# A change to a kernel

A Trainium2 kernel in raw Bass. Each change is traced through the code before it is run; then its result is given, and at the end why.

## The inputs

From the reference program:

~~~python
D_MODEL = 1024
BATCH = 1
SEQ = 256
DEPTH = 2
MEM_LEN = 256
N_EVEN = (DEPTH + 1) // 2
N_ODD = DEPTH // 2
EPS = 1e-6
NEG_BIG = -1e30
TINY = 1e-30
HGRN_HEADS = 4
HGRN_DK = 128
HGRN_DV = 128
HGRN_WIDTH = HGRN_HEADS * HGRN_DK
HGRN_CHUNK = 64
CONV_CH = D_MODEL - HGRN_WIDTH
CONV_WIDTH = 31
EVEN_IN = 4 * HGRN_WIDTH + 2 * CONV_CH
DA_HEADS = 8
DA_HEAD_DIM = 64
DA_VDIM = 2 * DA_HEAD_DIM
ODD_IN = 3 * DA_HEADS * 2 * DA_HEAD_DIM
Q_BLOCK = 128
REL_BUCKETS = 32
REL_MAX_DIST = 128
XA_HEADS = 4
XA_HEAD_DIM = D_MODEL // XA_HEADS
N_GROUPS = 4
EXPERTS_PER_GROUP = 4
N_EXPERTS = N_GROUPS * EXPERTS_PER_GROUP
TOP_K = 2
EXPERT_FF = 512
kernel_name = "hybrid_hgrn2_conv_diffattn_hmoe"
_drawn_inputs = setup_inputs
def setup_inputs(seed: int = 0) -> dict:
    key = jax.random.key(seed)
    ks = iter(jax.random.split(key, 40))
    nrm = lambda shape, scale: jax.random.normal(next(ks), shape, jnp.float32) * scale
    gain = lambda shape: 1.0 + nrm(shape, 0.05)
    D = D_MODEL
    return {
        "x": nrm((BATCH, SEQ, D), 1.0),
        "mem": nrm((BATCH, MEM_LEN, D), 1.0),
        "rel_bias": nrm((REL_BUCKETS, DA_HEADS), 0.5),
        "mem_norm_g": gain((D,)),
        "final_norm_g": gain((D,)),
        "hgrn_lb": nrm((N_EVEN, HGRN_WIDTH), 0.5),
        "norm_mix_g": gain((DEPTH, D)),
        "norm_xattn_g": gain((DEPTH, D)),
        "norm_ffn_g": gain((DEPTH, D)),
        "even_w_in": nrm((N_EVEN, D, EVEN_IN), D ** -0.5),
        "even_w_out": nrm((N_EVEN, HGRN_HEADS * HGRN_DV + CONV_CH, D), (HGRN_HEADS * HGRN_DV + CONV_CH) ** -0.5),
        "hgrn_norm_g": gain((N_EVEN, HGRN_DV)),
        "conv_dw": nrm((N_EVEN, CONV_WIDTH, CONV_CH), CONV_WIDTH ** -0.5),
        "conv_db": nrm((N_EVEN, CONV_CH), 0.02),
        "conv_ln_g": gain((N_EVEN, CONV_CH)),
        "conv_ln_b": nrm((N_EVEN, CONV_CH), 0.02),
        "odd_w_qkv": nrm((N_ODD, D, ODD_IN), D ** -0.5),
        "odd_w_out": nrm((N_ODD, DA_HEADS * DA_VDIM, D), (DA_HEADS * DA_VDIM) ** -0.5),
        "lam_q1": nrm((N_ODD, DA_HEAD_DIM), 0.1),
        "lam_k1": nrm((N_ODD, DA_HEAD_DIM), 0.1),
        "lam_q2": nrm((N_ODD, DA_HEAD_DIM), 0.1),
        "lam_k2": nrm((N_ODD, DA_HEAD_DIM), 0.1),
        "subln_g": gain((N_ODD, DA_VDIM)),
        "xa_wq": nrm((DEPTH, D, D), D ** -0.5),
        "xa_wkv": nrm((DEPTH, D, 2 * D), D ** -0.5),
        "xa_wo": nrm((DEPTH, D, D), D ** -0.5),
        "moe_w_grp": nrm((DEPTH, D, N_GROUPS), D ** -0.5),
        "moe_b_grp": nrm((DEPTH, N_GROUPS), 0.01),
        "moe_w_exp": nrm((DEPTH, D, N_EXPERTS), D ** -0.5),
        "moe_b_exp": nrm((DEPTH, N_EXPERTS), 0.01),
        "moe_w1": nrm((DEPTH, N_EXPERTS, D, EXPERT_FF), D ** -0.5),
        "moe_w3": nrm((DEPTH, N_EXPERTS, D, EXPERT_FF), D ** -0.5),
        "moe_w2": nrm((DEPTH, N_EXPERTS, EXPERT_FF, D), EXPERT_FF ** -0.5),
    }
def setup_inputs(seed=0):
    import zlib
    import numpy as np
    out = dict(_drawn_inputs(seed))
    spreads = {}
    factors = {'moe_b_grp': 3.312, 'moe_b_exp': 8.0}
    for name, (base, spread) in spreads.items():
        noise = np.random.default_rng([zlib.crc32(name.encode()), seed]).standard_normal(out[name].shape)
        drawn = base * np.exp(spread * noise) if base else spread * noise
        out[name] = __import__('jax').numpy.asarray(drawn.astype(out[name].dtype))
    for name, factor in factors.items():
        out[name] = (out[name] * factor).astype(out[name].dtype)
    return out
~~~

## The kernel

This version passes the check below. Parts that the changes do not touch are left out, as marked.

~~~python
import math
from contextlib import ExitStack
import numpy as np
import concourse.bass as bass
from concourse import mybir
F32 = mybir.dt.float32
I32 = mybir.dt.int32
R32 = mybir.dt.float32r
ALU = mybir.AluOpType
ACT = mybir.ActivationFunctionType
AX = mybir.AxisListType
P = 128
D, S, M = 1024, 256, 256
KD = D // P
TB = S // P
DEPTH = 2
EPS = 1e-6
# ... lines 18 to 28 left out
HH = 4
# ... lines 30 to 33 left out
RELS = 32
LEVELS = 7
# ... lines 36 to 46 left out
MIXC = (LEVELS + 1) * P + HH * CONVW
EARLY = 256 + DH + BW
def t5_onehot():
    rel = 2 * P - 1 - np.arange(BW)
    n = np.maximum(rel, 0)
    half = RELS // 2
    nf = np.maximum(n, 1).astype(np.float32)
    large = half + (np.log(nf / half) / np.float32(math.log(128 / half)) * half).astype(np.int32)
    bucket = np.where(n < half, n, np.clip(large, 0, RELS - 1))
# ... lines 56 to 60 left out
def shape_constants():
# ... lines 62 to 68 left out
    for lev in range(1, LEVELS + 1):
# ... lines 70 to 74 left out
class Own:
# ... lines 76 to 79 left out
    def inc(self, ins, sem):
        self.n[sem.name] = self.n.get(sem.name, 0) + 1
        ins.then_inc(sem, 1)
        self.last = (sem, self.value(sem))
    def wait(self, back=0):
        self.eng.wait_ge(self.last[0], self.last[1] - back)
# ... lines 86 to 93 left out
def build(nc, a, out):
    ctx = ExitStack()
    with ctx:
# ... lines 97 to 106 left out
        xs = sb("xs", [P, TB, D])
# ... lines 108 to 126 left out
        masks = mixc[:, 0:(LEVELS + 1) * P].rearrange("p (l t) -> p l t", t=P)
        dwT = mixc[:, (LEVELS + 1) * P:].rearrange("p (c j) -> p c j", j=CONVW)
# ... lines 129 to 132 left out
        bn, mv, crt, crs = st[:, 104:116], st[:, 116:120], st[:, 120:122], st[:, 122:124]
# ... lines 134 to 137 left out
        cve = st[:, 138:140]
# ... lines 139 to 155 left out
        qh = carve(3072, [1024])
# ... lines 157 to 159 left out
        upad = carve(7168, [HH, PAD + S])
        cacc = carve(8312, [HH, S])
# ... lines 162 to 166 left out
        scoresT = xs[:, 0, :].rearrange("p (a b) -> p a b", b=P)
        crossT = carve(0, [HH, P])
        oh = carve(9336, [TB, 512])
        ohsq = carve(11384, [TB, 512])
        cnorm = carve(10360, [TB, 512])
        csilu = carve(11384, [HH, S])
# ... lines 173 to 206 left out
        r16 = [carve(7036 + 32 * i, [TB, NE]) for i in range(8)]
        r1 = [carve(7292 + 2 * i, [TB, 1]) for i in range(10)]
        gate = carve(7312, [TB, NE])
        rank = carve(7344, [TB, NE + 2])
        nx = carve(7382, [NE])
        cumx = carve(7414, [NE + 1])
        zeros = carve(7432, [512])
        fgain = carve(7944, [D])
        spare = [nc.alloc_sbuf_tensor_at("spare", [P, UNIT], F32, offset=offsets["kmem"])[:, :],
                 carve(8968, [UNIT])]
        def bank(b):
            return ps[:, b, :]
        def pair(pj):
            b = 2 * (pj % 2)
            return ps[:, b:b + 2, :]
        landed = [sem(f"landed{i}") for i in range(SLOTS)]
        spare_in = [sem(f"spare{i}_in") for i in range(2)]
        names = """x_in mem_in small_in mixc_in early_in t5_stored t5_in
            fgain_in out_done piece_hi piece_lo piece_used hi_ready lo_ready b_ready kt_zero kt_ready proj_done proj_read_act proj_read_dve act_step dve_step upad_zero
# ... lines 226 to 232 stand in the diff
            rl_done rexp_in rexp_ready member_ready rank_done table_ready
            psel_ready g_done hsel_used hsel_ready h_done sil_ready hid_ready t_done hturn_ready pturn_ready scatter_done y_done ysb_ready
            expert_done w13_free y_out
            xp xg xh xH xsil xhid xT xt xY xy xdone xstep""".split()
        q = {n: sem(n) for n in names}
        (x_in, mem_in, small_in, mixc_in, early_in, t5_stored, t5_in,
         fgain_in, out_done, piece_hi, piece_lo, piece_used, hi_ready, lo_ready, b_ready, kt_zero, kt_ready, proj_done, proj_read_act, proj_read_dve, act_step, dve_step, upad_zero,
# ... lines 240 to 246 stand in the diff
         rl_done, rexp_in, rexp_ready, member_ready, rank_done, table_ready,
         psel_ready, g_done, hsel_used, hsel_ready, h_done, sil_ready, hid_ready, t_done, hturn_ready, pturn_ready, scatter_done, y_done, ysb_ready,
         expert_done, w13_free, y_out,
         xp, xg, xh, xH, xsil, xhid, xT, xt, xY, xy, xdone, xstep) = (q[n] for n in names)
        XSTEPS = 4
        def col_unit(w, c, by_row):
            v = w.rearrange("(p k) n -> p k n", k=KD) if by_row else w.rearrange("(k p) n -> p k n", p=P)
            return v[:, :, c * 512:(c + 1) * 512]
        def proj_source(L, u):
            if u < 6:
                if L == 0:
                    return col_unit(a["even_w_in"][0], (5, 4, 1, 0, 2, 3)[u], True)
                return col_unit(a["odd_w_qkv"][0], u, True)
            if u < 10:
                return col_unit(a["xa_wkv"][L], u - 6, True)
            if u < 12:
                return col_unit((a["even_w_out"] if L == 0 else a["odd_w_out"])[0], u - 10, False)
            if u < 14:
                return col_unit(a["xa_wq"][L], u - 12, True)
# ... lines 266 to 304 left out
            return split_at(L, u) * KD + k, hi[:, k % PIECES, :], lo[:, k % PIECES, :]
        def wait_piece_used(eng, L, u, k):
            n, k = split_at(L, u), k - PIECES
            if k < 0:
                n, k = n - 1, k + KD
            if n < 0:
                return
            if k == KD - 1:
                L_, i_ = divmod(n, len(SPLIT))
                eng.wait_ge(proj_done, L_ * PROJ + SPLIT[i_] + 1)
            else:
                eng.wait_ge(piece_used, n * (KD - 1) + k + 1)
        def turn_lo(L, t_):
            return hTlo[t_] if L == 0 and t_ in (T_MIX, T_OUT) else hTlo[2]
        def norm_turn(n):
            return {N_MIX0: (0, T_MIX), N_XA0: (0, T_XA), N_MIX1: (1, T_MIX), N_XA1: (1, T_XA)}.get(n)
        def plain_turns(n):
            return sum(norm_turn(m) is None for m in range(n + 1))
        def halves(b_, lev):
# ... lines 324 to 330 stand in the diff
            sp.dma_start(x[:, :, :], a["x"][0].rearrange("(b p) d -> p b d", p=P)).then_inc(x_in, 16)
            sp.wait_ge(small_in, 16)
            for L in range(DEPTH):
                for u in range(PROJ):
                    if u >= SLOTS:
                        sp.wait_ge(proj_done, L * PROJ + u - SLOTS + 1)
                    elif L > 0:
                        e = NE - 2 + u // EU
                        if u % EU == EU - 1:
                            sp.wait_ge(expert_done, (L - 1) * EX_DONE + e + 2)
                        else:
                            sp.wait_ge(w13_free, (L - 1) * NE + e + 1)
                    s_ = slot(L, u)
                    sp.dma_start(ring[:, s_, :].rearrange("p (k n) -> p k n", k=KD),
                                 proj_source(L, u)).then_inc(landed[s_], 16)
                    if (L, u) == (0, 0):
                        sp.dma_start(norm_buffers(N_MEM)[0], a["mem"][0].rearrange("(b p) d -> p b d", p=P)
                                     ).then_inc(mem_in, 16)
                        sp.dma_start(mixc[:, :], a["mixc"]).then_inc(mixc_in, 16)
                def load_expert(e, j, r):
                    s_ = slot(L, PROJ + EU * j + r)
                    if r < 2:
                        w = a["moe_w1" if r == 0 else "moe_w3"][L]
                        dst, done = (ring[:, s_, :], landed[s_]) if type(e) is not int or e != EXTRA else (spare[r], spare_in[r])
# ... lines 355 to 393 left out
        def _(pool):
# ... lines 395 to 411 left out
            def weigh_k(lev):
# ... lines 413 to 416 left out
                else:
                    pool.wait_ge(lev_done, lev - 1)
                g_.tensor_tensor(halves(Kt[lev % 2], lev)[0], halves(kh, lev)[0], halves(Ebuf[lev % 2], lev)[0],
                                 ALU.mult).then_inc(kt_ready, 1)
            for L in range(DEPTH):
                for u in SPLIT:
# ... lines 423 to 427 left out
                    if (L, u) == (0, 5):
                        for lev in range(1, LEVELS + 2):
# ... lines 430 to 432 left out
                        weigh_k(LEVELS + 1)
        @block.scalar
        def _(act):
# ... lines 436 to 439 left out
            def t5_rows():
                act.wait_ge(t5_row, 1)
                own.inc(s.activation(t5stage, bank(2)[0:DH, 0:BW], ACT.Copy), t5_read)
                own.wait()
                act.dma_start(bias_dram.ap(), t5stage).then_inc(t5_stored, 16)
            def constants():
                act.wait_ge(lb_zero, 1)
                own.inc(s.activation(lbe, lbz, ACT.Exp), lb_exp)
                act.wait_ge(lam_dot, 2)
                own.inc(s.activation(lamexp, lam2, ACT.Exp), lam_exp)
            def norm(n):
                src, dst, _ = norm_buffers(n)
                if n > N_MEM:
                    own.inc(s.activation(tbl, ones[:, 0:1], ACT.Sqrt), act_step)
# ... lines 454 to 456 left out
                own.inc(s.activation(rt, ms, ACT.Sqrt), rt_ready)
# ... lines 458 to 460 left out
            def split(L, u, half):
                for k in range(4 * half, 4 * half + 4):
                    n, hi, _ = piece(L, u, k)
                    if k == 0:
                        act.wait_ge(landed[slot(L, u)], arrival(L, u))
                    wait_piece_used(act, L, u, k)
                    own.inc(s.activation(hi, ring[:, slot(L, u), k * 512:(k + 1) * 512], ACT.Copy), piece_hi)
            def turn_hi(src, b, scale=1.0):
                own.inc(s.activation(hThi[:, 2 * b:2 * b + 2, :], src, ACT.Copy, scale=scale), hi_ready)
            def norm_T(n):
                if norm_turn(n) is not None:
# ... lines 472 to 480 left out
                    own.inc(s.activation(norm_buffers(n)[2][:, k, :], bank(4 + k // 2)[:, (k % 2) * S:(k % 2 + 1) * S],
                                         ACT.Copy, scale=gains[:, n, k:k + 1]), hT_act)
            def read_unit(L, u, dst, func=ACT.Copy):
                act.wait_ge(proj_done, L * PROJ + u + 1)
                own.inc(s.activation(dst, pair(L * PROJ + u), func), proj_read_act)
            def read_unit_T(L, u, dst, func=ACT.Copy):
                act.wait_ge(proj_done, L * PROJ + u + 1)
                own.inc(s.activation(dst, pair(L * PROJ + u).rearrange("p a (f t) -> p (a f) t", f=2), func),
                        proj_read_act)
            def flat(v):
                return v.rearrange("p (a b) -> p a b", a=2)
            def mixer0():
                def level_exp(lev):
                    act.wait_ge(arg_ready, 2 * lev)
                    own.inc(s.activation(Ebuf[lev % 2], Ebuf[lev % 2], ACT.Exp), exp_ready)
                split(0, 0, 1)
                split(0, 1, 0)
                read_unit(0, 0, flat(cacc[:, :, :].rearrange("p a b -> p (a b)")), ACT.Sigmoid)
                norm_T(N_MEM)
# ... lines 500 to 516 stand in the diff
                split(0, 5, 1)
                level_exp(1)
                level_exp(2)
                read_unit(0, 5, gh[:, :, :], ACT.Sigmoid)
                level_exp(3)
                read_unit_T(0, 6, kmem[:, 0:4, :])
                level_exp(4)
                level_exp(5)
                read_unit_T(0, 7, kmem[:, 4:8, :])
                level_exp(6)
                level_exp(7)
                read_unit(0, 8, vmem[:, :, 0:512])
                level_exp(8)
                act.wait_ge(o_done, 1)
                own.inc(s.activation(oh[:, :, :], ps[:, 4:6, :], ACT.Copy), o_read)
                own.wait()
                own.inc(s.activation(ohsq[:, :, :], oh[:, :, :], ACT.Square), o_sq)
# ... lines 534 to 545 stand in the diff
                    own.inc(s.activation(csilu[:, c, :], bank(4 + c // 2)[:, (c % 2) * S:(c % 2 + 1) * S], ACT.Silu,
                                         bias=vecs[:, R_LNB + c:R_LNB + c + 1],
                                         scale=vecs[:, R_LNG + c:R_LNG + c + 1]), cs_ready)
                for b in range(2):
                    act.wait_ge(cs_ready, 2 * b + 2)
                    turn_hi(csilu[:, 2 * b:2 * b + 2, :], 2 + b)
                out_units(0)
            def out_units(L):
                split(L, 10, 1)
                split(L, 11, 0)
                split(L, 11, 1)
                split(L, 12, 0)
            def read_memory(u):
                if u < 8:
                    read_unit_T(1, u, kmem[:, 4 * (u - 6):4 * (u - 5), :])
                else:
                    read_unit(1, u, vmem[:, :, 512 * (u - 8):512 * (u - 7)])
            def mixer1():
                act.wait_ge(t5_stored, 16)
                act.dma_start(biasrev, bass.AP(bias_dram, 0, [[1, P], [BW, DH], [1, 2 * P]])).then_inc(t5_in, 16)
                for u in range(4):
                    split(1, u, 1)
                    split(1, u + 1, 0)
# ... lines 569 to 574 left out
                split(1, 4, 1)
                split(1, 5, 0)
                read_unit(1, 4, vd[:, :, 0:512])
                split(1, 5, 1)
                read_unit(1, 5, vd[:, :, 512:1024])
# ... lines 580 to 600 left out
                split(1, 10, 0)
                act.wait_ge(do_read, DH)
                own.inc(s.activation(odsq, od[:, :, :], ACT.Square), o_sq)
                read_memory(9)
                act.wait_ge(oms_ready, 2)
                own.inc(s.activation(ort, oms, ACT.Sqrt), ort_ready)
# ... lines 607 to 610 left out
            def cross_attention(L):
                split(L, 12, 1)
                split(L, 13, 0)
                read_unit_T(L, 12, qx[:, 0:4, :])
                split(L, 13, 1)
# ... lines 616 to 627 left out
                split(L, 14, 0)
# ... lines 629 to 631 left out
                split(L, 14, 1)
                split(L, 15, 0)
                split(L, 15, 1)
            def moe(L):
# ... lines 636 to 644 left out
                with act.Fori(0, NE // 2) as it:
                    own.enter(it, per)
                    for j in range(2):
                        act.wait_ge(h_done, it * 2 + (L * NE + j + 1))
                        own.inc(s.activation(sil, bank(4)[:, 0:S], ACT.Silu), sil_ready)
# ... lines 650 to 653 left out
                        with act.If(x1 > x0):
                            with act.Fori(x0, x1) as X:
                                act.wait_ge(xH, X + 1)
                                s.activation(silx, bank(4)[:, 0:S], ACT.Silu).then_inc(xsil, 1)
# ... lines 658 to 660 left out
                if L + 1 < DEPTH:
                    split(L + 1, 0, 0)
            norm(N_MIX0)
            norm_T(N_MIX0)
            split(0, 0, 0)
# ... lines 666 to 683 left out
        def _(dve):
            v = nc.vector
            own = Own(dve)
            def step(ins, sem_=None):
                own.inc(ins, dve_step if sem_ is None else sem_)
                own.wait()
            def constants():
                lbv = vecs[:, R_LB:R_LB + 4]
                dve.wait_ge(small_in, 16)
                step(v.tensor_tensor(lbz, lbv, lbv, ALU.subtract), lb_zero)
                dve.wait_ge(early_in, 16)
                for i in range(2):
                    own.inc(v.tensor_tensor_reduce(lamrow[:, 2 * i, :], lamrow[:, 2 * i, :], lamrow[:, 2 * i + 1, :],
                                                   1.0, 0.0, ALU.mult, ALU.add, lam2[:, i:i + 1]), lam_dot)
                dve.wait_ge(lb_exp, 1)
                step(v.reciprocal(lbr, lbe))
                step(v.tensor_tensor(lbp, lbe, lbr, ALU.mult))
                step(v.tensor_tensor(lb, lbp, lbp, ALU.subtract))
                step(v.tensor_scalar(oml, lb, -1.0, 1.0, ALU.mult, ALU.add))
                step(v.tensor_scalar(sub, vecs[:, R_SUB:R_SUB + 1], 1.0 - LAM_INIT, None, ALU.mult))
                dve.wait_ge(lam_exp, 1)
                step(v.tensor_tensor(lamd, lamexp[:, 1:2], lamexp[:, 0:1], ALU.subtract))
                step(v.memset(lamv[:, 0:2], 1.0))
                for i in range(2):
                    step(v.tensor_scalar(lamv[:, 2 + i:3 + i], lamd, LAM_INIT, None, ALU.subtract))
            def norm(n):
                src, dst, _ = norm_buffers(n)
                wait_source(dve, n, 1)
                step(v.tensor_tensor_reduce(dst[:, 1, :], src[:, 1, :], src[:, 1, :], 1.0, 0.0, ALU.mult, ALU.add,
                                            ss[:, 1:2]))
                dve.wait_ge(sq_act, n + 1)
                own.inc(v.tensor_scalar(ms, ss, 1.0 / D, EPS, ALU.mult, ALU.add), ms_ready)
# ... lines 716 to 718 left out
            def turn_lo_part(L, t_, b, src, gain=None, waits=True):
                if waits:
                    dve.wait_ge(hi_ready, 4 * (4 * L + t_) + b + 1)
                for k in range(2):
                    lo, hi = turn_lo(L, t_)[:, 2 * b + k, :], hThi[:, 2 * b + k, :].bitcast(F32)
                    done = lo_ready if k else dve_step
                    if gain is None:
                        own.inc(v.tensor_tensor(lo, src[:, k * S:(k + 1) * S], hi, ALU.subtract), done)
                    else:
                        own.inc(v.scalar_tensor_tensor(out=lo, in0=src[:, k * S:(k + 1) * S], scalar=gain(k), in1=hi,
                                                       op0=ALU.mult, op1=ALU.subtract), done)
            def norm_T(n):
                if norm_turn(n) is not None:
                    for b in range(4):
                        turn_lo_part(*norm_turn(n), b, bank(4 + b), lambda k: gains[:, n, 2 * b + k:2 * b + k + 1])
                    return
                for k in range(4, 8):
                    if k % 2 == 0:
                        dve.wait_ge(tr_done, 4 * n + k // 2 + 1)
                    own.inc(v.tensor_scalar(norm_buffers(n)[2][:, k, :], bank(4 + k // 2)[:, (k % 2) * S:(k % 2 + 1) * S],
                                            gains[:, n, k:k + 1], None, ALU.mult), hT_dve)
                own.wait()
            def add_unit(L, u):
# ... lines 742 to 752 stand in the diff
                wait_read(dve, 0, 2)
                for h in range(HH):
                    own.inc(v.tensor_scalar(fgate[:, h * S:(h + 1) * S], fgate[:, h * S:(h + 1) * S],
                                            oml[:, h:h + 1], lb[:, h:h + 1], ALU.mult, ALU.add), dve_step)
                own.wait()
                step(v.tensor_scalar(lntmp, fgate, 1e-30, LN_SPLIT, ALU.max, ALU.mult))
                own.inc(v.tensor_scalar(logf, fgate, 1.0 / LN_SPLIT, None, ALU.max), dve_step)
                step(v.tensor_scalar(lntmp, lntmp, 1.0, None, ALU.min), f_ready)
                own.inc(v.tensor_scalar(kh, fgate, -1.0, 1.0, ALU.mult, ALU.add), k_ready)
                step(v.memset(scanmask, 1.0))
                step(v.memset(scanmask.rearrange("p (a b) -> p a b", b=P)[:, :, 0:1], 0.0))
                dve.wait_ge(ln_ready, 1)
                step(v.tensor_tensor(logf, logf, lntmp, ALU.add))
                step(v.tensor_tensor_scan(bcum, scanmask, logf, 0.0, ALU.mult, ALU.add), b_ready)
            def mixer0():
                def mul(lev):
                    dve.wait_ge(exp_ready, lev)
                    if lev == 1:
                        wait_read(dve, 0, 3)
                        dve.wait_ge(proj_done, 6)
                        for b_ in Qt:
                            own.inc(v.memset(b_, 0.0), dve_step)
                        own.wait()
                    step(v.tensor_tensor(halves(Qt[lev % 2], lev)[1], halves(qh, lev)[1], halves(Ebuf[lev % 2], lev)[1],
                                         ALU.mult), lev_ready)
                def take(lev):
                    b_ = 4 + 2 * (lev % 2)
                    src = ps[:, b_:b_ + 2, :].rearrange("p a (n t) -> p (a n) t", t=P)
                    mk = masks[:, lev:lev + 1, :].to_broadcast([P, 8, P])
                    dve.wait_ge(lev_done, lev + 1)
                    if lev == 0:
                        step(v.tensor_tensor(scoresT, src, mk, ALU.mult), lev_read)
# ... lines 785 to 791 stand in the diff
                    if j is None:
                        return
                    for c in range(HH):
                        w = dwT[:, c, j:j + 1]
                        if j == 0:
                            ins = v.tensor_scalar(cacc[:, c, :], upad[:, c, 0:S], w, vecs[:, R_DB + c:R_DB + c + 1],
                                                  ALU.mult, ALU.add)
                        else:
                            ins = v.scalar_tensor_tensor(out=cacc[:, c, :], in0=upad[:, c, j:j + S], scalar=w,
                                                         in1=cacc[:, c, :], op0=ALU.mult, op1=ALU.add)
                        own.inc(ins, conv_done if j == CONVW - 1 else dve_step)
                    own.wait()
                constants()
                dve.wait_ge(t5_stored, 16)
                for b_ in Kt:
                    own.inc(v.memset(b_, 0.0), kt_zero)
                wait_read(dve, 0, 1)
                step(v.tensor_tensor(upad[:, :, PAD:], upad[:, :, PAD:], cacc[:, :, :], ALU.mult))
                dve.wait_ge(upad_zero, 1)
                dve.wait_ge(mixc_in, 16)
                for _ in range(TAPS_BEFORE):
                    tap()
                forget()
                for _ in range(TAPS_AFTER):
                    tap()
                mul(1)
                for lev in range(3, LEVELS + 2):
                    take(lev - 3)
                    mul(lev - 1)
                    for _ in range(TAPS_PER_LEVEL):
# ... lines 822 to 844 stand in the diff
                    own.inc(v.tensor_scalar(cnorm[:, b_, :], bank(4 + b_), mv[:, 2 * b_:2 * b_ + 1], crs[:, b_:b_ + 1],
                                            ALU.subtract, ALU.mult), cn_ready)
                for b_ in range(2):
                    turn_lo_part(0, T_OUT, b_, bank(6 + b_), lambda k: vecs[:, R_HG:R_HG + 1])
                for b_ in range(2):
                    turn_lo_part(0, T_OUT, 2 + b_, csilu[:, 2 * b_:2 * b_ + 2, :].rearrange("p a b -> p (a b)"))
                add_unit(0, 10)
                add_unit(0, 11)
            def mixer1():
                def front(j):
                    hp, i = j // 2, j % 2
                    nk = P * (i + 1)
                    dve.wait_ge(dsc_done, j + 1)
                    sc = ps[:, 4:6, :].rearrange("p m (h k) -> p m h k", h=2)
                    for m in range(2):
                        step(v.tensor_tensor(sD[i][:, m, :, 0:nk], sc[:, m, :, 0:nk],
                                             biasd[:, 2 * hp:2 * hp + 2, 2 * P - nk:2 * P], ALU.add), dsc_read)
                    own.inc(v.tensor_reduce(dmx[:, 4 * i:4 * i + 4].rearrange("p (m h) -> p m h", m=2),
                                            sD[i][:, :, :, 0:nk], AX.X, ALU.max, negate=True), dmax_ready)
                def back(j):
# ... lines 865 to 870 left out
                    own.inc(v.tensor_tensor(sD[i][:, 1, :, 0:nk], sD[i][:, 1, :, 0:nk],
                                            rc[:, 2:4].unsqueeze(2).to_broadcast([P, 2, nk]), ALU.mult), dve_step)
                    own.wait()
                    for h in range(2):
                        own.inc(v.scalar_tensor_tensor(out=sD[i][:, 0, h, 0:nk], in0=sD[i][:, 0, h, 0:nk],
                                                       scalar=rc[:, h:h + 1], in1=sD[i][:, 1, h, 0:nk],
                                                       op0=ALU.mult, op1=ALU.add), da_ready)
# ... lines 878 to 885 left out
                own.wait()
                head_norm(od, odsq, DH, 2)
                for b_ in range(TB):
                    o_ = od[:, b_, :].rearrange("p (h c) -> p h c", c=P)
                    own.inc(v.tensor_tensor(o_, o_, ors[:, 8 * b_:8 * b_ + 8].unsqueeze(2).to_broadcast([P, 8, P]),
                                            ALU.mult), on_ready)
# ... lines 892 to 911 left out
            def moe(L):
                n = N_FFN0 if L == 0 else N_FFN1
                norm_T(n)
                own.inc(v.memset(zeros, 0.0), dve_step)
                for b_ in (*pturn, ysb[0]):
                    own.inc(v.memset(b_, 0.0), dve_step)
                own.inc(v.memset(ysb[1], 0.0), ysb_ready)
                own.inc(v.memset(rank[:, :, NE:], -1.0), dve_step)
# ... lines 920 to 923 left out
                def build_psel(e):
                    for b_ in range(TB):
                        for j in range(2):
                            last = b_ == TB - 1 and j == 1
                            own.inc(v.tensor_scalar(psel[:, b_, j * CAP:(j + 1) * CAP], iota[:, 0:CAP],
                                                    at(rank, b_, e + j), None, ALU.is_equal),
                                    psel_ready if last else dve_step)
# ... lines 931 to 936 left out
                step(v.tensor_tensor(lg, ps[:, 0:TB, 0:NG + NE],
                                     rbias[L].unsqueeze(1).to_broadcast([P, TB, NG + NE]), ALU.add))
# ... lines 939 to 944 left out
                step(v.tensor_tensor(r16[0].rearrange("p b (g e) -> p b g e", g=NG), e16.rearrange("p b (g e) -> p b g e", g=NG),
                                     r4[2].unsqueeze(3).to_broadcast([P, TB, NG, EPG]), ALU.add))
# ... lines 947 to 951 left out
                step(v.scalar_tensor_tensor(out=r16[4], in0=r16[3], scalar=-2 * BIG, in1=r16[0], op0=ALU.mult, op1=ALU.add))
# ... lines 953 to 958 left out
                step(v.tensor_tensor(r16[1], r16[3], r16[5], ALU.add), member_ready)
                dve.wait_ge(rexp_ready, 2 * L + 2)
                step(v.tensor_reduce(r1[2], r4[1], AX.X, ALU.add))
                step(v.reciprocal(r1[3], r1[2]))
                step(v.tensor_scalar(r1[9], r1[8], 1.0, None, ALU.add))
# ... lines 964 to 968 left out
                step(v.tensor_tensor(gate, r16[6], r16[7], ALU.add))
                dve.wait_ge(rank_done, L + 1)
                rk = rank[:, :, 0:NE]
                step(v.tensor_scalar(rk, bank(5)[:, 0:TB * NE].rearrange("p (b e) -> p b e", b=TB), 1.0, None, ALU.add))
# ... lines 973 to 977 left out
                step(v.tensor_tensor(cnt, r16[1][:, 0, :], r16[1][:, 1, :], ALU.add))
                step(v.tensor_scalar(nx, cnt, float(CAP), None, ALU.is_gt))
                for i in range(2, S // CAP):
                    step(v.tensor_scalar(cumx[:, 0:NE], cnt, float(CAP * i), None, ALU.is_gt))
                    step(v.tensor_tensor(nx, nx, cumx[:, 0:NE], ALU.add))
                step(v.tensor_copy(cumx[:, 0:1], xcarry))
                step(v.tensor_tensor_scan(cumx[:, 1:NE + 1], ones[:, 0:NE], nx, xcarry, ALU.mult, ALU.add))
                step(v.tensor_copy(xcarry, cumx[:, NE:NE + 1]))
                step(v.tensor_copy(xtab[:, :], cumx), table_ready)
                def build_pgate(e, o):
                    for b_ in range(TB):
                        for j in range(2):
                            at_ = (j ^ o) * CAP
                            own.inc(v.tensor_scalar(pgate[o][:, b_, at_:at_ + CAP], iota[:, 0:CAP], at(rank, b_, e + j),
                                                    at(gate, b_, e + j), ALU.is_equal, ALU.mult), dve_step)
                def take_gather(half, g, at_=6):
                    dve.wait_ge(g_done, g)
                    own.inc(v.tensor_tensor(hsel[:, 4 * half:4 * half + 4, :], bank(at_).rearrange("p (k t) -> p k t", t=P),
                                            gains[:, n, 4 * half:4 * half + 4].unsqueeze(2).to_broadcast([P, 4, P]),
# ... lines 997 to 1000 left out
                own.wait()
                per = {dve_step: 3 + 8, psel_ready: 1, hid_ready: 2, hturn_ready: 2, pturn_ready: 2, hsel_ready: 2}
# ... lines 1003 to 1026 left out
                for b_ in range(TB):
                    own.inc(v.tensor_tensor(x[:, b_, :].rearrange("p (c n) -> p c n", c=2),
                                            x[:, b_, :].rearrange("p (c n) -> p c n", c=2),
                                            ps[:, 2 * b_:2 * b_ + 2, :], ALU.add), x_new)
                own.wait()
            def further(e, n):
                x0, x1 = rounds(v, e)
                with dve.If(x1 > x0):
                    with dve.Fori(x0, x1) as X:
                        own.wait()
# ... lines 1037 to 1079 left out
        def _(pe):
# ... lines 1081 to 1106 left out
            def split_unit(L, u, t_, transposed, first=False):
# ... lines 1108 to 1111 left out
                h_lo = turn_lo(L, t_)
                for k in range(KD):
                    n, w_hi, w_lo = piece(L, u, k)
                    if first and k % 2 == 0:
                        pe.wait_ge(lo_ready, 4 * (4 * L + t_) + k // 2 + 1)
# ... lines 1117 to 1126 left out
            def unit(L, u, src, transposed, part=None):
# ... lines 1128 to 1133 left out
                if transposed:
                    for f in range(4) if part is None else (2 * part, 2 * part + 1):
# ... lines 1136 to 1138 left out
                else:
                    for b in range(TB) if part is None else (part,):
# ... lines 1141 to 1145 left out
            def mixer0():
                def level(lev):
                    if lev == 0:
                        kk, qq = kh, qh
                        pe.wait_ge(k_ready, 1)
                        wait_read(pe, 0, 3)
                    else:
                        kk, qq = Kt[lev % 2], Qt[lev % 2]
                        pe.wait_ge(lev_ready, lev)
                        pe.wait_ge(kt_ready, lev)
                    if lev == LEVELS + 1:
                        pe.wait_ge(lev_read, LEVELS)
                        for h in range(HH):
                            ins = t.matmul(bank(4)[:, h * P:(h + 1) * P], kk[:, h * S:h * S + P],
                                           qq[:, h * S + P:(h + 1) * S], start=True, stop=True)
                        ins.then_inc(cross_done, 1)
                        return
                    if lev >= 2:
                        pe.wait_ge(lev_read, lev - 1)
                    for i in range(8):
                        at = i * P
                        ins = t.matmul(bank(4 + 2 * (lev % 2) + i // 4)[:, (i % 4) * P:(i % 4 + 1) * P],
                                       kk[:, at:at + P], qq[:, at:at + P], start=True, stop=True)
                    ins.then_inc(lev_done, 1)
                keep_clock(12, 0)
                split_unit(0, 0, T_MIX, True, True)
                norm_T(N_MEM)
                pe.wait_ge(t5_read, 1)
                for u in range(1, 4):
                    split_unit(0, u, T_MIX, True)
                wait_hT(N_MEM)
                split_unit(0, 4, T_MIX, False)
                level(0)
# ... lines 1179 to 1188 stand in the diff
                    t.matmul(bank(4)[:, hv], scoresT[:, 2 * h, :], vh[:, 0, hv], start=True, stop=True)
                for h in range(HH):
                    hv = slice(h * P, (h + 1) * P)
                    t.matmul(bank(5)[:, hv], scoresT[:, 2 * h + 1, :], vh[:, 1, hv], start=True, stop=False)
                    ins = t.matmul(bank(5)[:, hv], crossT[:, h, :], vh[:, 0, hv], start=False, stop=True)
                ins.then_inc(o_done, 1)
                pe.wait_ge(conv_done, HH)
                pe.wait_ge(o_read, 1)
                for b in range(TB):
                    for c in range(HH):
                        ins = t.transpose(bank(4 + b)[:, c * P:(c + 1) * P], cacc[:, c, b * P:(b + 1) * P], ident)
                ins.then_inc(ct_done, 1)
                unit(0, 9, memT, False, part=1)
                pe.wait_ge(on_ready, 1)
                for h in range(HH):
                    for b in range(TB):
                        at = (h % 2) * S + b * P
                        ins = t.transpose(bank(6 + h // 2)[:, at:at + P], oh[:, b, h * P:(h + 1) * P], ident)
                ins.then_inc(ot_done, 1)
                pe.wait_ge(cn_ready, TB)
                for c in range(HH):
# ... lines 1210 to 1216 left out
            def mixer1():
# ... lines 1218 to 1266 left out
                pe.wait_ge(on_ready, 1 + TB)
# ... lines 1268 to 1306 left out
            def moe(L):
# ... lines 1308 to 1325 left out
                def gather(half, ks=range(4), to=6):
                    for k in (4 * half + k_ for k_ in ks):
# ... lines 1328 to 1333 left out
                def first(it, j, tokens, done, start_sem=None, half_used=None, half_ready=None):
                    for r in range(2):
                        if type(it) is int and it == EXTRA // 2 and j == 0:
# ... lines 1337 to 1342 left out
                        for k in range(KD):
                            if r == 0 and k == KD // 2 and half_ready is not None:
                                pe.wait_ge(hsel_ready, half_ready)
                            for c in range(2):
                                ins = t.matmul(bank(4)[64 * c:64 * c + 64, r * S:(r + 1) * S], tokens[:, k, :],
                                               w[:, k, c, :], start=(k == 0), stop=(k == KD - 1))
                                if start_sem is not None:
                                    ins.then_inc(start_sem, 1)
                                    start_sem = None
                            if r == 1 and k == KD // 2 - 1 and half_used is not None:
# ... lines 1353 to 1361 left out
                def second(it, j, hidden, dst, swap, done):
                    pe.wait_ge(landed[slot(L, PROJ + EU * j + 2)], where(it, j, 2))
                    w = ring[:, slot(L, PROJ + EU * j + 2), :].rearrange("p (c m n) -> p c m n", c=2, m=2)
                    for c in range(2):
                        for m in range(2):
                            at = m * P + c * CAP
                            for o in range(2):
                                half = slice(64 * (o ^ swap), 64 * (o ^ swap) + 64)
                                ins = t.matmul(dst[half, :], hidden[:, at:at + CAP],
# ... lines 1371 to 1381 left out
                def where(it, j, r):
                    u, skipped = PROJ + EU * j + r, 0
                    if j == 0 and r < 2 and (type(it) is not int or it > 0):
# ... lines 1385 to 1395 left out
                def experts(it):
                    for j in range(2):
# ... lines 1398 to 1423 left out
                        with pe.If(x1 > x0):
                            with pe.Fori(x0, x1) as X:
# ... lines 1426 to 1439 left out
                                for b in range(TB):
                                    for o in range(2):
                                        half = slice(64 * o, 64 * o + 64)
                                        ins = t.matmul(bank(2 * b + o), tsbx[half, b * P:(b + 1) * P], ysbx[half, :],
# ... lines 1444 to 1465 left out
def lay_out(inputs):
# ... lines 1467 to 1481 left out
    arrays["in_mixc"] = np.concatenate(
        [masks, g["conv_dw"][0].reshape(CONVW, HH, P).transpose(2, 1, 0).reshape(P, -1)], 1)
# ... lines 1484 to 1501 left out
~~~

## The check

Each version is built for the chip and then run in the instruction-level simulator with its race detector on. The run must end, and the outputs must be finite and agree with the reference within bounds. A version can fail by a data race, a semaphore race, a deadlock, NaN or inf, wrong values, a read of memory that it has not written, or a refusal by the build. The simulator fills memory that was never written with NaN and refuses most reads of bytes that still belong to an earlier tile.

## Change 1, to the kernel above

~~~diff
--- before.py
+++ after.py
@@ -226,7 +226,7 @@
             t5_row t5_read t5_turned t5_ready lb_zero lb_exp lam_dot lam_exp
             sq_act ms_ready rt_ready rs_ready xs_act xs_dve tr_done cs_ready hT_act hT_dve x_new
             f_ready ln_ready k_ready conv_done arg_ready exp_ready lev_ready
-            lev_done lev_read cross_done cross_read o_done o_read o_sq oms_ready ort_ready on_ready
+            lev_done lev_read scores_ready cross_done cross_read o_done o_read o_sq oms_ready ort_ready on_ready
             ot_done ct_done cv_ready cr_ready cn_ready cb_done
             xsc_done xmax_ready xexp_ready xp_ready xpt_done xpt_read xo_done
             dsc_done dsc_read dmax_ready dexp_ready da_ready dat_done dat_read do_done do_read
@@ -240,7 +240,7 @@
          t5_row, t5_read, t5_turned, t5_ready, lb_zero, lb_exp, lam_dot, lam_exp,
          sq_act, ms_ready, rt_ready, rs_ready, xs_act, xs_dve, tr_done, cs_ready, hT_act, hT_dve, x_new,
          f_ready, ln_ready, k_ready, conv_done, arg_ready, exp_ready, lev_ready,
-         lev_done, lev_read, cross_done, cross_read, o_done, o_read, o_sq, oms_ready, ort_ready, on_ready,
+         lev_done, lev_read, scores_ready, cross_done, cross_read, o_done, o_read, o_sq, oms_ready, ort_ready, on_ready,
          ot_done, ct_done, cv_ready, cr_ready, cn_ready, cb_done,
          xsc_done, xmax_ready, xexp_ready, xp_ready, xpt_done, xpt_read, xo_done,
          dsc_done, dsc_read, dmax_ready, dexp_ready, da_ready, dat_done, dat_read, do_done, do_read,
@@ -324,7 +324,7 @@
             m = 2 ** (lev - 1)
             w = b_.rearrange("p (n s m) -> p n s m", s=2, m=m)
             return w[:, :, 0, :], w[:, :, 1, :], m
-        TAPS_BEFORE, TAPS_AFTER, TAPS_PER_LEVEL = 6, 11, 3
+        TAPS_BEFORE, TAPS_AFTER, TAPS_PER_LEVEL = 3, 14, 3
         block = ctx.enter_context(nc.Block())
         @block.sync
         def _(sp):
@@ -500,17 +500,17 @@
                 split(0, 1, 1)
                 act.wait_ge(tr_done, 4 * (N_MEM + 1))
                 split(0, 2, 0)
+                constants()
                 read_unit_T(0, 1, upad[:, :, PAD:])
-                constants()
                 split(0, 2, 1)
                 split(0, 3, 0)
                 read_unit(0, 2, flat(fgate), ACT.Sigmoid)
                 split(0, 3, 1)
-                split(0, 4, 0)
-                read_unit(0, 3, flat(qh), ACT.Silu)
                 act.wait_ge(f_ready, 1)
                 own.inc(s.activation(lntmp, lntmp, ACT.Ln), act_step)
                 own.inc(s.activation(logf, logf, ACT.Ln), ln_ready)
+                split(0, 4, 0)
+                read_unit(0, 3, flat(qh), ACT.Silu)
                 split(0, 4, 1)
                 split(0, 5, 0)
                 read_unit(0, 4, vh[:, :, :])
@@ -534,12 +534,12 @@
                 split(0, 10, 0)
                 act.wait_ge(oms_ready, 1)
                 own.inc(s.activation(ort[:, 0:8], oms[:, 0:8], ACT.Sqrt), ort_ready)
+                act.wait_ge(cv_ready, 1)
+                own.inc(s.activation(crt, cve, ACT.Sqrt), cr_ready)
                 read_unit(0, 9, vmem[:, :, 512:1024])
                 act.wait_ge(ot_done, 1)
                 for b in range(2):
                     turn_hi(bank(6 + b).rearrange("p (f t) -> p f t", f=2), b, vecs[:, R_HG:R_HG + 1])
-                act.wait_ge(cv_ready, 1)
-                own.inc(s.activation(crt, cve, ACT.Sqrt), cr_ready)
                 for c in range(HH):
                     if c % 2 == 0:
                         act.wait_ge(cb_done, c // 2 + 1)
@@ -742,11 +742,13 @@
                 h = (u % 2) * 512
                 dve.wait_ge(proj_done, L * PROJ + u + 1)
                 step(v.tensor_tensor(x[:, :, h:h + 512], x[:, :, h:h + 512], pair(L * PROJ + u), ALU.add), proj_read_dve)
-            def head_norm(o, osq, nh, blocks):
+            def head_norm(o, osq, nh, blocks, meanwhile=None):
                 n = nh * TB
                 dve.wait_ge(o_sq, blocks)
                 step(v.tensor_reduce(oss[:, 0:n], osq.rearrange("p b (h c) -> p (b h) c", c=P), AX.X, ALU.add))
                 own.inc(v.tensor_scalar(oms[:, 0:n], oss[:, 0:n], 1.0 / P, EPS, ALU.mult, ALU.add), oms_ready)
+                if meanwhile is not None:
+                    meanwhile()
                 dve.wait_ge(ort_ready, blocks)
                 step(v.reciprocal(ors[:, 0:n], ort[:, 0:n]))
             def forget():
@@ -785,7 +787,7 @@
                     else:
                         t_ = lntmp.rearrange("p (n t) -> p n t", t=P)
                         step(v.tensor_tensor(t_, src, mk, ALU.mult), lev_read)
-                        step(v.tensor_tensor(scoresT, scoresT, t_, ALU.add))
+                        step(v.tensor_tensor(scoresT, scoresT, t_, ALU.add), scores_ready if lev == LEVELS else None)
                 taps = iter(range(CONVW))
                 def tap():
                     j = next(taps, None)
@@ -822,23 +824,24 @@
                         tap()
                 take(LEVELS - 1)
                 mul(LEVELS + 1)
-                take(LEVELS)
                 dve.wait_ge(cross_done, 1)
                 step(v.tensor_copy(crossT[:, :, :], bank(4).rearrange("p (n t) -> p n t", t=P)), cross_read)
+                take(LEVELS)
                 for _ in range(CONVW):
                     tap()
-                head_norm(ohsq, ohsq, HH, 1)
+                def channel_stats():
+                    dve.wait_ge(ct_done, 1)
+                    for b_ in range(TB):
+                        own.inc(v.bn_stats(bn[:, 6 * b_:6 * b_ + 6], bank(4 + b_)), dve_step)
+                    own.wait()
+                    for b_ in range(TB):
+                        own.inc(v.bn_aggr(mv[:, 2 * b_:2 * b_ + 2], bn[:, 6 * b_:6 * b_ + 6]), dve_step)
+                    own.wait()
+                    own.inc(v.tensor_scalar(cve, mv.rearrange("p (b t) -> p b t", t=2)[:, :, 1], EPS, None, ALU.add), cv_ready)
+                head_norm(ohsq, ohsq, HH, 1, channel_stats)
                 o_ = oh[:, :, :].rearrange("p b (h c) -> p (b h) c", c=P)
                 step(v.tensor_tensor(o_, o_, ors[:, 0:8].unsqueeze(2).to_broadcast([P, 8, P]), ALU.mult))
                 step(v.tensor_tensor(oh[:, :, :], oh[:, :, :], gh[:, :, :], ALU.mult), on_ready)
-                dve.wait_ge(ct_done, 1)
-                for b_ in range(TB):
-                    own.inc(v.bn_stats(bn[:, 6 * b_:6 * b_ + 6], bank(4 + b_)), dve_step)
-                own.wait()
-                for b_ in range(TB):
-                    own.inc(v.bn_aggr(mv[:, 2 * b_:2 * b_ + 2], bn[:, 6 * b_:6 * b_ + 6]), dve_step)
-                own.wait()
-                own.inc(v.tensor_scalar(cve, mv.rearrange("p (b t) -> p b t", t=2)[:, :, 1], EPS, None, ALU.add), cv_ready)
                 dve.wait_ge(cr_ready, 1)
                 step(v.reciprocal(crs, crt))
                 for b_ in range(TB):
@@ -1179,10 +1182,12 @@
                 split_unit(0, 5, T_MIX, False)
                 for half in range(7):
                     unit(0, 6 + half // 2, memT, half < 4, part=half % 2)
-                    level(half + 1)
-                level(8)
+                    if half < 6:
+                        level(half + 1)
+                level(LEVELS + 1)
+                level(LEVELS)
                 wait_read(pe, 0, 4)
-                pe.wait_ge(lev_read, LEVELS + 1)
+                pe.wait_ge(scores_ready, 1)
                 pe.wait_ge(cross_read, 1)
                 for h in range(HH):
                     hv = slice(h * P, (h + 1) * P)
~~~

### Trace

1. The diff, hunk by hunk.
 - Names and unpack: one new semaphore, `scores_ready`.
 - Taps: `TAPS_BEFORE, TAPS_AFTER` go from 6, 11 to 3, 14 (`cacc`, `upad`, `conv_done`).
 - ACT, early: `constants()` moves before `read_unit_T(0, 1, ...)`. The two Ln activations (`lntmp`, `logf`, `ln_ready`) move before `split(0, 4, 0)` and the Silu into `qh`.
 - ACT, late: the Sqrt of `cve` into `crt` moves before `read_unit(0, 9)` and the `ot_done` wait.
 - `head_norm`: optional callback between `oms_ready` and the `ort_ready` wait.
 - `take`: the add of level 7 increments `scores_ready`.
 - DVE: the `crossT` copy from bank 4 moves before `take(LEVELS)`; the bn statistics become the callback.
 - PE: `level(8)` is issued before `level(7)`; the wait `lev_read >= 8` becomes `scores_ready >= 1`.

2. The new name. It sits between `lev_read` and `cross_done` in both the string and the tuple, so every later name keeps its own semaphore. The string held 115 names and now holds 116. `landed` and `spare_in` add a few, against the 256 on the core, of which some are reserved. This closes.

3. Taps. Before the level loop there are 3 + 14 = 17, the same as 6 + 11. The loop runs lev = 3..8, six trips of 3, so the iterator of 31 ends inside it; `next(taps, None)` makes the rest empty. Tap 0 initializes `cacc` after the waits on `upad_zero` and `mixc_in`, which still precede it. `conv_done` still receives 4 increments at j = 30. `forget()` starts three taps sooner, but its first line is `wait_read(dve, 0, 2)`. Its printed operands are `fgate`, `logf`, `lntmp`, `kh` and `scanmask`, not the tap operands. Same result.

4. ACT, early: can `constants()` ahead of the read of unit 1 block? It waits `lb_zero >= 1` and `lam_dot >= 2`. DVE increments both in its own `constants()`, after only `small_in` and `early_in`, before `wait_read(dve, 0, 1)`. DVE then waits `lb_exp` and `lam_exp`, which ACT now gives sooner. No edge from those DVE lines to the read of unit 1 is printed, so there is no cycle.

5. ACT, Ln earlier: `act.wait_ge(f_ready, 1)` now precedes `split(0, 4, 0)`. DVE reaches `f_ready` after the read of units 0, 1 and 2, three taps, and `forget`. ACT has already issued `split(0, 3, 1)` and the read of unit 2. PE needs no pieces past those of unit 2 for proj_done 3. No printed wait on that path needs a piece of unit 4. The pool line that gives `upad_zero` is left out; ACT already stood at `f_ready` before `split(0, 4, 1)` in the old order, so only the first half of unit 4 is newly behind it. Then PE unit 4 gets its pieces, and unit 5, whose pair is banks 2 and 3, gets the read of unit 3 after that. `level(0)` waits `k_ready` and `wait_read(pe, 0, 3)`, so the later `qh` is still covered. `mul(1)` also has `wait_read(dve, 0, 3)`. The scan waits `ln_ready`, which still follows both Ln activations. Closed as far as printed.

6. PE order, with `LEVELS = 7`. After half 5 (unit 8, part 1) comes `level(6)` into banks 4 and 5, the seventh `lev_done`. Half 6 runs unit 9 part 0 and no level. `level(8)` then waits `lev_ready >= 8`, `kt_ready >= 8` and `lev_read >= 7`.
 - Does anything needed for these depend on `level(7)`? DVE's last loop trip, lev = 8, is `take(5)`, `mul(7)`, taps; then `take(6)` waits `lev_done >= 7`, which levels 0..6 supply, and gives lev_read 7. `mul(8)` waits `exp_ready >= 8`.
 - ACT's `level_exp(8)` stands after `read_unit(0, 8)`, proj_done 9, supplied by half 5. It also waits `arg_ready >= 16`; the pool lines that produce the arguments are left out.
 - Pool's `weigh_k(8)` takes the branch `pool.wait_ge(lev_done, lev - 1)`, that is 7, again levels 0..6.
 So nothing printed needs the eighth `lev_done` before `level(8)`.

7. Operands with the two levels swapped. Level 8 reads `Kt[0]` and `Qt[0]`; level 7 reads `Kt[1]` and `Qt[1]`. `Qt[0]` is overwritten by `mul(8)` only after `take(6)` saw level 6 finished; `Kt[0]` only after lev_done 7. Nothing printed writes `Kt[1]` or `Qt[1]` after level 7's products, because the last level is 8. `level(7)` then waits `lev_ready >= 7`, `kt_ready >= 7` and `lev_read >= 6`, all already met. Its banks 6 and 7 were last written by level 5 and read by `take(5)`, the sixth `lev_read`. Every one of these matmuls has start=True, and nothing accumulates across them. Closed.

8. DVE beside PE in PSUM. DVE copies bank 4 to `crossT` after `cross_done`, while PE may write banks 6 and 7 for level 7. The Trainium skill's PSUM page describes a collision as two engines in one bank and quadrant; these banks differ. Then `take(7)` waits `lev_done >= 8`, the count after levels 0..7, and reads banks 6 and 7. PE's next writes to banks 4 and 5 follow `cross_read >= 1` and `scores_ready >= 1`. ACT's read of banks 4 and 5 follows `o_done`. No collision.

9. Is `scoresT` complete at the output matmuls? `lev_read` increments at the mask product, before the add. Formerly `cross_read` came after the last add and covered it; now `cross_read` is earlier. The replacement, `step(v.tensor_tensor(scoresT, scoresT, t_, ALU.add), scores_ready if lev == LEVELS else None)`, increments on the add itself, and PE waits for 1. For lev 1..6, None selects `dve_step` in `step`. Exactly one increment can meet the wait. Closed by that line.

10. Does writing `crossT` sooner hurt an alias? `crossT` is `carve(0, [HH, P])`, elements 0..511. After it, `take(7)` writes `lntmp` and `scoresT`, and level 7 reads `Kt[1]` and `Qt[1]`. `scoresT` is in `xs`. The offsets of `lntmp`, `Kt` and `Qt` are left out, so overlap with elements 0..511 cannot be shown. `Kt` is zeroed before `fgate` is used and `Qt` waits for proj_done 6, which says nothing definite. This remains a risk without a printed fault.

11. The callback. `oms_ready` is given, then DVE waits `ct_done`. PE gives it after `conv_done >= 4`, already issued by DVE before `head_norm`, and `o_read >= 1`, which ACT gives before `o_sq`. `ct_done` precedes PE's `on_ready` wait. ACT takes `oms_ready`, gives `ort_ready`, then waits `cv_ready`, which DVE gives before it waits `ort_ready`. ACT's order is therefore served with no cycle: `ot_done` is needed only later, after `on_ready`. proj_done 10 comes from unit 9 part 1, behind `ct_done` only on PE's queue.

12. Data of the callback. bn_stats writes `bn`, `own.wait()`, bn_aggr writes `mv`, `own.wait()`, then `cve` with `cv_ready`. These same-engine reads have the semaphore waits that the Trainium skill's Vector page asks for. Columns 104:116, 116:120, 120:122, 122:124 and 138:140 are disjoint. The columns of `oss`, `oms`, `ort` and `ors` are left out; an overlap is not shown. `ohsq` is consumed by the reduction before `csilu` is written, since that needs `cb_done` after `cn_ready`. Banks 4 and 5 are held until `cn_ready`.

13. Weighing. Every count closes: lev_done 7 then 8, lev_read 7 before level 8, cross_read and scores_ready before the outputs. The riskiest new access is PE's read of `scoresT`, closed by `pe.wait_ge(scores_ready, 1)`. The residual risk is an unseen overlay of `crossT` or of the statistics columns. The forecast is a pass.

Verdict before the run: it passes the check (chance of passing: 86 in 100).

### Result

The version passed the check.

## Why change 1 passed

A near version failed with a data race:

~~~text
RaceCondition: Single-core race (core 0)
READ(xs) without proper synchronization with prior op WRITE(xs) which is DVE instruction #201, but this READ is only synchronized with DVE instructions through #200.
Prior Instruction I-2018 : DVE TensorTensor wait:S[lev_read]>=8 out=[dt.float32@xs_set:[[2048, 128], [1, 1024]]] in=[dt.float32@xs_set:[[2048, 128], [1, 1024]], dt.float32@xs_set+1024:[[2048, 128], [1, 1024]]] op=AluOpType.add  update:S[dve_step]++1
[cut]
~~~

From that version to this one:

~~~diff
--- before.py
+++ after.py
@@ -227,5 +227,5 @@
             sq_act ms_ready rt_ready rs_ready xs_act xs_dve tr_done cs_ready hT_act hT_dve x_new
             f_ready ln_ready k_ready conv_done arg_ready exp_ready lev_ready
-            lev_done lev_read cross_done cross_read o_done o_read o_sq oms_ready ort_ready on_ready
+            lev_done lev_read scores_ready cross_done cross_read o_done o_read o_sq oms_ready ort_ready on_ready
             ot_done ct_done cv_ready cr_ready cn_ready cb_done
             xsc_done xmax_ready xexp_ready xp_ready xpt_done xpt_read xo_done
@@ -241,5 +241,5 @@
          sq_act, ms_ready, rt_ready, rs_ready, xs_act, xs_dve, tr_done, cs_ready, hT_act, hT_dve, x_new,
          f_ready, ln_ready, k_ready, conv_done, arg_ready, exp_ready, lev_ready,
-         lev_done, lev_read, cross_done, cross_read, o_done, o_read, o_sq, oms_ready, ort_ready, on_ready,
+         lev_done, lev_read, scores_ready, cross_done, cross_read, o_done, o_read, o_sq, oms_ready, ort_ready, on_ready,
          ot_done, ct_done, cv_ready, cr_ready, cn_ready, cb_done,
          xsc_done, xmax_ready, xexp_ready, xp_ready, xpt_done, xpt_read, xo_done,
@@ -501,6 +501,6 @@
                 act.wait_ge(tr_done, 4 * (N_MEM + 1))
                 split(0, 2, 0)
+                constants()
                 read_unit_T(0, 1, upad[:, :, PAD:])
-                constants()
                 split(0, 2, 1)
                 split(0, 3, 0)
@@ -788,5 +788,5 @@
                         t_ = lntmp.rearrange("p (n t) -> p n t", t=P)
                         step(v.tensor_tensor(t_, src, mk, ALU.mult), lev_read)
-                        step(v.tensor_tensor(scoresT, scoresT, t_, ALU.add))
+                        step(v.tensor_tensor(scoresT, scoresT, t_, ALU.add), scores_ready if lev == LEVELS else None)
                 taps = iter(range(CONVW))
                 def tap():
@@ -1188,5 +1188,5 @@
                 level(LEVELS)
                 wait_read(pe, 0, 4)
-                pe.wait_ge(lev_read, LEVELS + 1)
+                pe.wait_ge(scores_ready, 1)
                 pe.wait_ge(cross_read, 1)
                 for h in range(HH):
~~~

The riskiest point is PE's first read of `scoresT`. In `take(7)` the mask product increments `lev_read`; the add into `scoresT` follows it. Before the change, the `crossT` copy came after `take(LEVELS)`, so `cross_read` covered the add through DVE's own waits. The change puts the copy first, and that cover is gone.

The passing version puts `scores_ready` on the last add (`scores_ready if lev == LEVELS else None`), and PE runs `pe.wait_ge(scores_ready, 1)` before its output matmuls. Only that add increments it.

The near version kept `pe.wait_ge(lev_read, LEVELS + 1)` and a plain add. Its message names the add on `xs` that waits `S[lev_read]>=8` and updates only `dve_step`. It says the READ is synchronized through DVE #200, while the add is #201. #200 is likely the product that raises `lev_read` to 8. The reader is cut off, but is likely a PE matmul on `scoresT`.

The deciding rule is in the message and the code: a wait must be on the increment of the write that is read, or on a later one ordered behind it. Moving `constants()` has no part in this pair.

The trace in hindsight. The forecast was right. Step 9 decided it: it found that `lev_read` precedes the add, that the old cover was `cross_read`, and that `scores_ready` replaces it. The points it rested on hold, but two sentences were too narrow. Step 5 says that only the first half of unit 4 is newly behind `f_ready`; the diff also puts `read_unit(0, 3, flat(qh), ACT.Silu)` behind it. Step 3's list of the printed operands of `forget` leaves out `bcum`, `oml` and `lb`. Neither changes the forecast. Recounted: 115 names before and 116 after; seven `lev_done` before `level(8)`, eight after `level(7)`; 17 taps before the level loop; banks 6 and 7 for level 7. Steps 5, 6, 10 and 12 left points on unprinted lines: the source of `upad_zero`, the `arg_ready` producers, the places of `lntmp`, `Kt` and `Qt`, and the statistics columns. For `lntmp` the message now answers: the add's second input is `xs` at +1024, so `lntmp` lies in `xs`, beside `scoresT`. The pass settles these in the simulator for this version; a chip run is not run.

To carry over. When a change moves a semaphore increment ahead of other work on its engine, list every earlier read and write that the increment used to cover, and check that each conflicting access on another engine now waits on an increment by that read or write, or on a later one ordered behind it, not by an instruction before it.
